# A change to a kernel

A Trainium2 kernel in raw Bass. Each change is traced through the code before it is run; then its result is given, and at the end why.

## The inputs

From the reference program:

~~~python
D_MODEL = 1024
BATCH = 1
SEQ = 256
DEPTH = 2
CTX_LEN = 256
GRID_W = 64
N_EVEN = (DEPTH + 1) // 2
N_ODD = DEPTH // 2
N_MOD = 6
NORM_EPS = 1e-6
D_LRU = D_MODEL // 2
LRU_HEADS = 8
LRU_HEAD_DIM = D_LRU // LRU_HEADS
LRU_CONV_W = 4
LRU_C = 8.0
D_CONV = D_MODEL // 2
CONF_WIDTH = 31
EVEN_IN = 2 * D_LRU + 2 * D_CONV
EVEN_OUT = D_LRU + D_CONV
HEAD_DIM = 128
N_Q_HEADS = D_MODEL // HEAD_DIM
N_KV_HEADS = 2
GQA_GROUP = N_Q_HEADS // N_KV_HEADS
ROT_AXIS_DIM = HEAD_DIM // 2
ROPE_THETA = 10000.0
Q_BLOCK = 128
ODD_IN = (N_Q_HEADS + 2 * N_KV_HEADS) * HEAD_DIM
N_EXPERTS = 16
N_GROUPS = 4
EXPERTS_PER_GROUP = N_EXPERTS // N_GROUPS
TOP_K = 2
D_EXPERT = D_MODEL // 2
kernel_name = 'hybrid_rglru_conformer_gqa_moe_dit'
~~~

The reference program's inputs, by name, type and shape:

~~~text
x: float32 [1, 256, 1024]
c: float32 [1, 1024]
ctx: float32 [1, 256, 1024]
c_ctx: float32 [1024]
ada_w: float32 [2, 1024, 6144]
ada_b: float32 [2, 6144]
norm_mix_g: float32 [2, 1024]
norm_ffn_g: float32 [2, 1024]
ev_w_in: float32 [1, 1024, 2048]
ev_w_out: float32 [1, 1024, 1024]
lru_conv_w: float32 [1, 4, 512]
lru_conv_b: float32 [1, 512]
lru_w_r: float32 [1, 2, 8, 64, 64]
lru_b_r: float32 [1, 2, 8, 64]
lru_w_i: float32 [1, 2, 8, 64, 64]
lru_b_i: float32 [1, 2, 8, 64]
lru_lambda: float32 [1, 2, 512]
cf_dw_w: float32 [1, 31, 512]
cf_dw_b: float32 [1, 512]
cf_ln_g: float32 [1, 512]
cf_ln_b: float32 [1, 512]
at_w_qkv: float32 [1, 1024, 1536]
at_w_out: float32 [1, 1024, 1024]
at_q_norm_g: float32 [1, 128]
at_k_norm_g: float32 [1, 128]
router_w: float32 [1024, 16]
router_bias: float32 [16]
exp_w_gate: float32 [2, 16, 1024, 512]
exp_w_up: float32 [2, 16, 1024, 512]
exp_w_down: float32 [2, 16, 512, 1024]
final_norm_g: float32 [1024]
~~~

## The kernel

This version passes the check below. Parts that the changes do not touch are left out, as marked.

~~~python
from contextlib import ExitStack
import numpy as np
import concourse.bass as bass
from concourse import mybir
F32 = mybir.dt.float32
BF16 = mybir.dt.bfloat16
I32 = mybir.dt.int32
ALU = mybir.AluOpType
ACT = mybir.ActivationFunctionType
AX = mybir.AxisListType.X
P = 128
D = 1024
KD = D // P
CTX, SEQ = 256, 256
TOK = CTX + SEQ
NT = TOK // P
CT = CTX // P
NMOD = 6
# ... lines 19 to 22 left out
JT = DL // P
# ... lines 24 to 26 left out
HEADS, KVH, DH = 8, 2, 128
# ... lines 28 to 31 left out
GMAX = 34
MAXT = TOK // MT
C_C, C_CC, C_MIXG, C_CONVB, C_CONVW = 0, 8, 16, 32, 36
# ... lines 35 to 38 left out
SH1, SC1, G1, SH2, SC2, G2 = range(NMOD)
LAT, CON = 0, 1
# ... lines 41 to 44 left out
PRE_SLOT = [3, 4, 5, 2, 0, 1, 2, 3, 4, 5, 3, 4, 5, 3, 0, 1, 2, 4, 3, 1, 5, 2, 4, 3]
# ... lines 46 to 58 left out
ADA_ROUTING = 3
CONV_FIRST = {2: 2, 5: 2, 8: 2, 11: 2}
CONV_AT = {1: 9, 2: 8, 3: 13, 4: 11, 5: 3, 6: 6, 7: 12, 8: 3, 9: 6, 10: 12, 11: 3, 12: 8, 13: 10, 14: 10}
MID_SLOT = [3, 4, 5, 0, 1, 2, 3, 4, 5, 3, 4]
SETS = 3
TRIOS = E // SETS
assert E == SETS * TRIOS + 1
def build(nc, a):
    assert len(PRE) == len(PRE_SLOT) and RING == 6
    pre_n, mid_n = ([slots.count(i) for i in range(3 * SETS)] for slots in (PRE_SLOT, MID_SLOT))
# ... lines 69 to 71 left out
    with ExitStack() as ctx:
        def sb(name, shape, dt=F32):
            return ctx.enter_context(nc.sbuf_tensor(name, shape, dt))
# ... lines 75 to 81 stand in the diff
        ring = sb("weight_ring", [P, RING, 4096])
        x = sb("x", [P, NT, D])
        hT = sb("hT", [P, KD, TOK])
        arena = sb("arena", [P, 15648])
        ident = sb("ident", [P, P])
# ... lines 87 to 96 left out
        epsc = sb("epsc", [P, 1])
# ... lines 98 to 101 left out
        mods = sb("mods", [P, 2, NMOD * KD, 2])
        a1 = sb("a1", [P, 2, KD, 2])
        wbd = sb("wbd", [P, 2, 2, JT, 64])
# ... lines 105 to 114 left out
        gates2 = sb("gates2", [P, 2, NT])
# ... lines 116 to 118 left out
        slot_tab = sb("slot_tab", [P, GMAX, 2])
        slot_cur = sb("slot_cur", [P, 2])
        ctl = sb("ctl", [P, 3, E], I32)
        att = sb("att", [P, 4, 16])
        qk_ss = sb("qk_ss", [P, 2, 24])
        def reg(off, n):
            return arena[:, off:off + n]
        xn = reg(0, 4096).rearrange("p (t d) -> p t d", t=NT)
# ... lines 127 to 131 left out
        xpad = reg(6400, JT * 2 * XP).rearrange("p (j s n) -> p j s n", j=JT, s=2)
        cat = reg(8480, 4096).rearrange("p (k n) -> p k n", k=KD)
        lru = reg(12576, 3072).rearrange("p (b w n) -> p b w n", b=2, w=3)
# ... lines 135 to 141 stand in the diff
        hrow = reg(0, 4096).rearrange("p (t d) -> p t d", t=NT)
        q = reg(4096, 2048).rearrange("p (t n) -> p t n", t=2)
        kv = reg(6144, 2048).rearrange("p (t n) -> p t n", t=NT)
# ... lines 145 to 154 left out
        xg_in = reg(1536, 512)
        actT = reg(2048, 256).rearrange("p (c n) -> p c n", c=2)
        y_sb = reg(2304, 512)
# ... lines 158 to 163 stand in the diff
        used = [sem(f"chunk_used{i}") for i in range(RING)]
# ... lines 165 to 167 left out
        s_part, s_col, s_red = sem("ada_partials"), sem("ada_transposed"), sem("ada_summed")
        s_mods = sem("mods_ready")
        s_ss = [sem(f"squares{i}") for i in range(5)]
        s_xn = [sem(f"xn_ready{i}") for i in range(2)]
        s_xT = [sem(f"xn_transposed{i}") for i in range(2)]
        s_hTd = [sem(f"hT_even{i}") for i in range(2)]
        s_hTa = [sem(f"hT_odd{i}") for i in range(2)]
# ... lines 175 to 177 left out
        s_kd = sem("decay_exp")
# ... lines 179 to 185 stand in the diff
        s_res = [sem(f"residual_added{l}") for l in range(2)]
        s_h = [sem(f"h_rows_ready{l}") for l in range(2)]
# ... lines 188 to 197 left out
        s_oh = sem("one_hots")
        s_id = sem("ids")
        s_rt = [sem(f"routed{l}") for l in range(2)]
        s_gt = [sem(f"gate_weights{l}") for l in range(2)]
# ... lines 202 to 213 left out
        s_y = [sem(f"tile_out{l}") for l in range(2)]
        s_yo = sem("tile_out_stored")
# ... lines 216 to 223 stand in the diff
        s_s, s_m, s_p, s_on = sem("score_product"), sem("score_max"), sem("prob_exp"), sem("head_out_scaled")
# ... lines 225 to 251 left out
        def toks(l):
# ... lines 253 to 259 stand in the diff
        def mask_b(l):
            n = len(toks(l))
            return rt(l, 0, 32).bitcast(BF16)[:, 0:16 * n].rearrange("p (t e) -> p t e", t=n)
        def oh_slot(l):
            n = len(toks(l))
            if l:
                return rt(l, 64, 512)[:, 0:2 * n * P].rearrange("p (i s) -> p i s", s=P)
            return rt(l, 64, 512).bitcast(BF16)[:, 0:2 * n * P].rearrange("p (i s) -> p i s", s=P)
        def oh_tile(l):
            n = len(toks(l))
            if l:
                return rt(l, 576, 408)[:, 0:2 * n * 3 * GMAX].rearrange("p (i w g) -> p i w g", w=3, g=GMAX)
            return rt(l, 576, 272).bitcast(BF16)[:, 0:2 * n * 2 * GMAX].rearrange("p (i w g) -> p i w g", w=2, g=GMAX)
        def score_sb(l):
# ... lines 274 to 279 stand in the diff
        @block.sync
        def _(sp):
            for i, (kind, l, c) in enumerate(PRE):
                slot = PRE_SLOT[i]
                if PRE_COUNT[i] > 1:
                    sp.wait_ge(used[slot], PRE_COUNT[i] - 1)
                sp.dma_start(wide(slot), chunk_src(kind, l, c)).then_inc(landed[slot], 16)
            def load(l, e, b, m):
                slot = 3 * b + m
                w = [a["exp_w_gate"][l], a["exp_w_up"][l], a["exp_w_down"][l]][m].rearrange("e (k p) n -> e p k n", p=P)
                sp.dma_start(deep(slot) if m == 2 else wide(slot), w[e]).then_inc(landed[slot], 16)
# ... lines 291 to 303 left out
            def experts(l):
# ... lines 305 to 315 left out
                else:
# ... lines 317 to 319 left out
                    sp.wait_ge(s_qkv, NT + 4)
                    load(l, 2, 2, 2)
                    sp.wait_ge(s_pt, 2 * HEADS)
                    sp.wait_ge(s_o, 2 * HEADS)
# ... lines 324 to 327 left out
                        load(l, 1, 1, m)
# ... lines 329 to 334 stand in the diff
                        end = sp.value_load(ctl[0:1, 2, bass.ds(trio * SETS + (b - SETS), 1)], min_val=1, max_val=32)
                        load_expert(l, trio * SETS + b, b, lambda m: expert_done(l, end, m), trio)
                end = sp.value_load(ctl[0:1, 2, E - 1 - SETS:E - SETS], min_val=1, max_val=32)
# ... lines 338 to 340 left out
            count = list(pre_n)
            for (kind, l, c), slot in zip(MID, MID_SLOT):
                if count[slot] == pre_n[slot]:
# ... lines 344 to 350 stand in the diff
            experts(1)
            for i in range(SEQ // P):
                sp.wait_ge(s_fin, i + 1)
                sp.dma_start(a["out"][0, P * i:P * i + P, :], fin[:, i, :]).then_inc(s_out, 16)
            sp.wait_ge(s_out, 16 * SEQ // P)
        @block.tensor
        def _(pe):
            mm = nc.tensor.matmul
            tr = nc.tensor.transpose
# ... lines 360 to 365 left out
            state = {"chunk": 0, "ada": 0}
# ... lines 367 to 391 left out
            def ada_columns(bank=7):
                n = state["ada"] - 1
                pe.wait_ge(s_part, n + 1)
                if n:
                    pe.wait_ge(s_red, n)
# ... lines 397 to 422 stand in the diff
                if j == 0:
                    slots[part] = early_chunk("in", 0, IN_CHUNK[part])
                slot = slots[part]
                if m >= 4:
                    before, jb = STEPS[m - 4]
                    pe.wait_ge(evac[before], (jb + 1) * (1 + (before == XA)))
                for k in range(KD):
                    if m == 0:
                        columns_ready(0, k)
                    last = mm(ps[:, m % 4, :], wide(slot)[:, k, P * j:P * j + P], hT[:, k, :],
                              start=(k == 0), stop=(k == KD - 1))
                last.then_inc(s_in, 1)
                if m - 1 in ADA_AFTER:
                    ada_columns()
# ... lines 437 to 441 left out
                if m in UNIT_AT:
# ... lines 443 to 449 left out
                    for g in range(2):
                        for hf in (0, 64):
# ... lines 452 to 465 stand in the diff
                    slot = early_chunk("out0", 0, c) if first else next_chunk()
# ... lines 467 to 515 left out
            def router(l):
                n = len(toks(l))
                def logits(i0, i1, count):
# ... lines 519 to 524 left out
                    pe.wait_ge(s_rpe[l], count)
                    pe.wait_ge(s_red, state["ada"])
# ... lines 527 to 530 left out
                rows_transpose(l, n - 1)
# ... lines 532 to 537 stand in the diff
                   skip_group_check=True)
# ... lines 539 to 548 left out
                pe.wait_ge(s_oh, l + 1)
                for i in range(2 * n):
                    last = mm(ps[:, 4, 0:(2 + l) * GMAX], oh_slot(l)[:, i, :], oh_tile(l)[:, i, :, :].rearrange("p w g -> p (w g)"),
                              start=(i == 0), stop=(i == 2 * n - 1))
# ... lines 553 to 560 stand in the diff
                        pe.wait_ge(s_xg0, 16 * l + 16)
                    else:
                        pe.wait_ge(s_xg[l], count + (-1))
# ... lines 564 to 573 left out
            def moe(l):
# ... lines 575 to 578 left out
                if l:
                    pe.wait_ge(s_gt[1], 1)
                    for bank in range(4, 8):
                        half = 512 * (bank % 2)
# ... lines 583 to 585 left out
                def tiles_of(trio, b, first, end):
# ... lines 587 to 589 left out
                    with pe.Fori(first, end) as g:
# ... lines 591 to 598 left out
                        def act_transpose(c):
                            pe.wait_ge(s_ac[l], g * 2 + (c + 1))
                            dst = ps[:, 1, 256 + P * c:256 + P * c + P] if l else ps[:, 3 + 3 * c, 0:P]
# ... lines 602 to 638 left out
                if l:
                    pe.wait_ge(s_y[l], end + 1)
                    pe.wait_ge(s_spr, end + 1)
                    combine_tile()
# ... lines 643 to 666 stand in the diff
                c, i = un // 2, un % 2
                bank = QT_BANK[un]
# ... lines 669 to 679 left out
            pe.wait_ge(s_red, state["ada"])
            for un in range(4):
# ... lines 682 to 684 left out
                for k in range(KD):
                    if un == 2 and k == 3:
                        transpose_heads(0)
# ... lines 688 to 694 stand in the diff
                last.then_inc(s_qkv, 1)
# ... lines 696 to 698 left out
                if un == 1:
                    pe.wait_ge(s_qkve, NT)
                    pe.wait_ge(s_qn, 1)
                    for kh in range(KVH):
# ... lines 703 to 709 stand in the diff
            pe.wait_ge(s_qn, 4)
# ... lines 711 to 750 left out
        def _(dve):
# ... lines 752 to 757 left out
            def link(ins):
                dve.wait_ge(s_dve, mark(ins))
# ... lines 760 to 769 left out
            dve.sem_inc(s_pc, 1)
            def normalise(l, dst=None):
                invert(rstd[:, l, :])
                for t in range(NT):
                    v.tensor_scalar(xn[:, t, :], x[:, t, :], rstd[:, l, t:t + 1], None, ALU.mult).then_inc(s_xn[l], 1)
            def modulate_columns(l):
                for k in range(0, KD, 2):
                    dve.wait_ge(s_xT[l], k + 1)
                    for vv, lo in ((CON, 0), (LAT, CTX)):
# ... lines 779 to 784 stand in the diff
            def sum_columns(count, bank=7):
                for _ in range(count):
                    n = ada[0]
# ... lines 788 to 790 left out
                    v.tensor_reduce(mods[:, l, 4 * c:4 * c + 4, :],
                                    ps[:, bank, :].rearrange("p (i g m) -> p i m g", i=4, g=4)[:, :, 0:2, :], AX,
                                    ALU.add).then_inc(s_red, 1)
            def add_bias(l, c0, c1):
                dve.wait_ge(s_red, ada[0])
# ... lines 796 to 913 left out
            def add_residual(l, tiles, bc_of, after):
                n_t = len(tiles)
                for c in range(2):
                    for i, t in enumerate(tiles):
# ... lines 918 to 922 left out
                        tmp = junk[:, 512 * (m % 2):512 * (m % 2) + 512]
# ... lines 924 to 927 left out
            def moe_norm(l, i, gain, shift):
# ... lines 929 to 933 left out
                v.tensor_tensor(hrow[:, t - CT * l, :], hrow[:, t - CT * l, :], (mb, mb1)[l][shift], ALU.add).then_inc(s_h[l], 1)
            dve.wait_ge(s_fill, 32)
            def after_residual(c, i):
                if c == 0 and i == 0 or 4 * c + i - 1 in ADA_DURING:
                    sum_columns(1)
                if c:
# ... lines 940 to 945 stand in the diff
                w = E * n
# ... lines 947 to 953 stand in the diff
                    b4, e4 = (z.rearrange("p (m i j) -> p m i j", i=4, j=4) for z in (before, equal))
                    vj = src.unsqueeze(2).to_broadcast([P, m, 4, 4])
                    vi = src.unsqueeze(3).to_broadcast([P, m, 4, 4])
# ... lines 957 to 1007 left out
                def choice_gates():
# ... lines 1009 to 1013 left out
                    for c in range(2):
                        link(v.tensor_tensor(e4[:, c, :, :], val3, hl3[:, c, :].unsqueeze(2).to_broadcast([P, n, E]), ALU.is_equal))
# ... lines 1016 to 1022 stand in the diff
                link(v.tensor_tensor(d3, starts, hl.unsqueeze(2).to_broadcast([P, m, GMAX]), ALU.is_le))
# ... lines 1024 to 1036 left out
                link(v.tensor_tensor(oh_slot(l), s_.unsqueeze(2).to_broadcast([P, m, P]),
                                     iota_s[:, :].unsqueeze(1).to_broadcast([P, m, P]), ALU.is_equal))
                dve.sem_inc(s_oh, 1)
# ... lines 1040 to 1046 stand in the diff
                dve.sem_inc(s_rt[l], 1)
                if l:
                    link(v.tensor_scalar(slot_tab[:, :, 0], ids, 0.5, pcol[:, 3:4], ALU.mult, ALU.subtract))
# ... lines 1050 to 1069 stand in the diff
                    dve.wait_ge(s_gu[l], g * 2 + 3)
                    for c in range(2):
                        v.tensor_tensor(act_in[:, P * c:P * c + P], act_sl[:, P * c:P * c + P], ps[:, 2, P * c:P * c + P],
                                        ALU.mult).then_inc(s_ac[l], 1)
                    if l:
# ... lines 1075 to 1081 left out
                        v.tensor_tensor(y_sb, ps[:, 3, :], mb[1][:, 0:512], ALU.mult).then_inc(s_y[l], 1)
                    else:
                        dve.wait_ge(s_at[l], g * 2 + 1)
# ... lines 1085 to 1106 stand in the diff
            route(0)
# ... lines 1108 to 1118 stand in the diff
                if t >= 1:
# ... lines 1120 to 1122 left out
            dve.sem_inc(s_mods, 1)
# ... lines 1124 to 1173 left out
            scale = float(DH) ** -0.5
# ... lines 1175 to 1212 left out
        def _(act):
# ... lines 1214 to 1235 left out
            def squares(row, which, tiles, after=None):
                for i, t in enumerate(tiles):
# ... lines 1238 to 1241 left out
                    at = i if which == 4 else t
# ... lines 1243 to 1250 left out
            ada = [0]
            def ada_read(bank=6):
                n = ada[0]
                slot, count = ADA_AT[n]
                act.wait_ge(used[slot], count)
                if n >= 2:
                    act.wait_ge(s_col, n - 1)
                s.activation(ada_part[:, n % 2, :], ps[:, bank, :], ACT.Copy).then_inc(s_part, 1)
                ada[0] += 1
            for n in range(4):
                ada_read()
            def modulate_columns(l):
                for k in range(1, KD, 2):
                    act.wait_ge(s_xT[l], k + 1)
                    for vv, lo in ((CON, 0), (LAT, CTX)):
# ... lines 1266 to 1271 stand in the diff
            s.activation(lam_t[:, 0, :], lam_t[:, 0, :], ACT.Exp, scale=-1.0).then_inc(s_act, 1)
# ... lines 1273 to 1300 left out
            for m, (part, j) in enumerate(STEPS):
                act.wait_ge(s_in, m + 1)
                bank = ps[:, m % 4, :]
# ... lines 1304 to 1307 left out
                elif part == XA:
# ... lines 1309 to 1311 left out
                    s.activation(u[:, j, :], bank, ACT.Identity, scale=par[:, wc:wc + 1],
                                 bias=par[:, C_CONVB + j:C_CONVB + j + 1]).then_inc(s_xa, 1)
                elif part == GA:
                    act.wait_ge(s_sq1, 2 * j + 2)
                    s.activation(u[:, j, :], bank, ACT.Gelu_apprx_tanh).then_inc(s_ga, 1)
# ... lines 1317 to 1320 left out
                if m in UNIT_AT:
# ... lines 1322 to 1328 stand in the diff
                s.activation(hT[:, j, :], cat[:, JT + j, :], ACT.Square).then_inc(s_sqc, 1)
            ada_read()
            act.wait_ge(s_var, 1)
            rms(ln_r, ps[:, 5, :], 1.0)
            for j in range(JT):
# ... lines 1334 to 1343 stand in the diff
                if l and i:
                    act.wait_ge(s_rp[l], i)
                at = 0 if l else P * i
                s.activation(h_cols[l][:, :, at:at + P].rearrange("p (b k) n -> p b k n", b=2),
                             ps[:, 4:6, :].rearrange("p b (k n) -> p b k n", k=4), ACT.Copy).then_inc(s_h2[l], 1)
# ... lines 1349 to 1364 left out
            def router(l):
                n = len(toks(l))
                for count, (i0, i1) in enumerate(((0, n - 1), (n - 1, n))):
                    if count:
                        rows_columns(l, n - 1)
                        s.activation(att[:, 3, 0:1], epsc[:, 0:1], ACT.Sigmoid)
                    act.wait_ge(s_rp[l], count + 1)
                    s.activation(ada_part[:, 0, P * i0:P * i1], ps[:, 6, P * i0:P * i1], ACT.Copy).then_inc(s_rpe[l], 1)
# ... lines 1373 to 1380 stand in the diff
                def tile_columns(count):
                    act.wait_ge(s_xt[l], count + 1)
                    s.activation(xgT.rearrange("p k n -> p (k n)"), ps[:, 0, :], ACT.Copy).then_inc(s_xgT[l], 1)
                if not l:
                    act.sem_inc(s_yo, 16)
                tile_columns(1)
                with act.Fori(0, total) as g:
# ... lines 1388 to 1390 left out
                    if not l:
                        act.wait_ge(s_y[0], g + 2)
                        rows = y_dram.rearrange("(g s) (h n) -> g h s n", s=MT, h=2)
                        for hf in range(2):
# ... lines 1395 to 1423 stand in the diff
            s.activation(sq_big[:, 0:1024].rearrange("p (t n) -> p t n", t=NT), kv[:, :, 0:KVH * DH], ACT.Square).then_inc(s_sq, 1)
            act.wait_ge(s_qss, 1)
            rms(qk_ss[:, 0, 0:8], qk_ss[:, 0, 0:8], DH)
            def query_columns(un):
                c, i = un // 2, un % 2
                act.wait_ge(s_qkT, 2 + un + 1)
                s.activation(qT[:, 4 * c:4 * c + 4, P * i:P * i + P], ps[:, QT_BANK[un], :].rearrange("p (h n) -> p h n", h=4),
                             ACT.Copy).then_inc(s_qkTe, 1)
# ... lines 1432 to 1439 left out
            scale = float(DH) ** -0.5
            def prob_exp(n):
# ... lines 1442 to 1444 left out
                s.activation(prob[:, n % 2, :], ps[:, SCORE_BANK[n % 3], :], ACT.Exp, scale=scale, bias=att[:, 0, n:n + 1],
                             accum_out=att[:, 1, n:n + 1]).then_inc(s_p, 1)
            def prob_columns(n):
# ... lines 1448 to 1450 left out
                s.activation(pT[:, n % 2, :, :], ps[:, 2 + n % 2, :].rearrange("p (k n) -> p k n", k=NT),
                             ACT.Copy).then_inc(s_pte, 1)
# ... lines 1453 to 1455 left out
            query_rms(1)
# ... lines 1457 to 1463 stand in the diff
            query_rms(2)
# ... lines 1465 to 1486 left out
        def _(pool):
            g = nc.gpsimd
            step = [0]
            def link(ins):
                step[0] += 1
                ins.then_inc(s_pool, 1)
                pool.wait_ge(s_pool, step[0])
# ... lines 1494 to 1530 left out
            g.dma_start(rbias[:, :], a["router_bias"].unsqueeze(0).to_broadcast([P, E])).then_inc(s_aux, 16)
            g.dma_start(qg[:, :], a["at_q_norm_g"].to_broadcast([P, DH])).then_inc(s_aux, 16)
            g.dma_start(kg[:, :], a["at_k_norm_g"].to_broadcast([P, DH])).then_inc(s_aux, 16)
# ... lines 1534 to 1538 left out
                            x[:, :, :]).then_inc(s_fill, 16)
# ... lines 1540 to 1546 stand in the diff
            row_in(mb[1], mod_dram[0][LAT, 0], s_g1)
# ... lines 1548 to 1552 left out
            def moe(l):
                tiles = toks(l)
                n = len(tiles)
                for i, t in enumerate(tiles):
                    pool.wait_ge(s_h[l], i + 1)
                    g.dma_start(h_dram[l][P * i:P * i + P, :], hrow[:, t - CT * l, :]).then_inc(s_hst[l], 16)
# ... lines 1559 to 1564 stand in the diff
                for k, dst, ready in ((0, xg, s_xg0), (1, xg_in, s_xgs[l])):
                    g.indirect_dma_start(dst, None, halves, bass.IndirectOffsetOnAxis(gidx[:, k:k + 1], 0)).then_inc(ready, 16)
                total = pool.value_load(ctl[0:1, 2, E - 1:E], min_val=E, max_val=32)
                if l:
                    pool.wait_ge(s_gt[1], 1)
                    g.dma_start(fing, a["final_norm_g"].unsqueeze(0).to_broadcast([P, D])).then_inc(s_aux, 16)
# ... lines 1571 to 1574 left out
                with pool.Fori(0, total + 0) as k:
# ... lines 1576 to 1585 left out
                    pool.sem_inc(s_pool, 1)
                    start()
                pool.wait_ge(s_xgs[l], total * 16 + 16)
                pool.sem_inc(s_pool, 1)
            def expert_rows():
                total = pool.value_load(ctl[0:1, 2, E - 1:E], min_val=E, max_val=32)
                pool.wait_ge(s_yo, total * 32 + 16)
                pool.sem_inc(s_pool, 1)
                for i in range(NT):
# ... lines 1595 to 1609 stand in the diff
            row_in(mb1[3], mod_dram[1][1], s_nr)
# ... lines 1611 to 1613 left out
QT_BANK = (2, 3, 3, 3)
ADA_AT = ([(PRE_SLOT[i], PRE_COUNT[i]) for i, (kind, _, _) in enumerate(PRE) if kind == "ada"] +
# ... lines 1616 to 1621 left out
def rope_table():
    grid_w, half = 64, 64
# ... lines 1624 to 1643 left out
~~~

## The check

Each version is built for the chip and then run in the instruction-level simulator with its race detector on. The run must end, and the outputs must be finite and agree with the reference within bounds. A version can fail by a data race, a semaphore race, a deadlock, NaN or inf, wrong values, a read of memory that it has not written, or a refusal by the build. The simulator fills memory that was never written with NaN and refuses most reads of bytes that still belong to an earlier tile.

## Change 1, to the kernel above

~~~diff
--- before.py
+++ after.py
@@ -75,7 +75,7 @@
         def sem(name):
             return ctx.enter_context(nc.semaphore(name))
         h_dram = [nc.dram_tensor(f"h_rows{l}", [(TOK, SEQ)[l], D], F32, kind="Internal").ap() for l in range(2)]
-        mod_dram = [nc.dram_tensor("mod_rows0", [2, 3, D], F32, kind="Internal").ap(),
+        mod_dram = [nc.dram_tensor("mod_rows0", [2, 4, D], F32, kind="Internal").ap(),
                     nc.dram_tensor("mod_rows1", [4, D], F32, kind="Internal").ap()]
         y_dram = nc.dram_tensor("y_rows", [32 * MT, D], F32, kind="Internal").ap()
         ps = ctx.enter_context(nc.psum_tensor("ps", [P, 8, 512], F32))
@@ -135,7 +135,8 @@
         prow = reg(8480, 3 * P).rearrange("p (i n) -> p i n", i=3)
         mb = [reg(12576, D), reg(13600, D), reg(4096, D), reg(5120, D), reg(6144, D), reg(7168, D)]
         junk = reg(14624, 1024)
-        mod_rows = [reg(1536, 2 * P)[0:24, :], junk[0:32, 0:P]]
+        mod_rows = [reg(1536, 2 * P)[0:24, :], junk[0:8, 0:2 * P], junk[0:32, 0:P]]
+        g2_diff, g2_lat, g2_mat = reg(12576, 512), reg(13088, 512), reg(13600, 512)
         mb1 = [mb[0], mb[1], x[:, 0, :], x[:, 1, :]]
         h_cols = [hT, mb[1].rearrange("p (k n) -> p k n", k=KD)]
         sq_row = [reg(3072, 1024), ada_part.rearrange("p b n -> p (b n)")]
@@ -158,6 +159,7 @@
         yg = reg(4096, 8192).rearrange("p (c t d) -> p c t d", c=2, t=NT)
         fin = reg(4096, 2048).rearrange("p (t d) -> p t d", t=2)
         fing = reg(12576, D)
+        oh_wide = wbd.rearrange("p g d j o -> p (g d j o)").rearrange("p (i s) -> p i s", i=2 * NT)
         after_lru = wbd.rearrange("p g d j o -> p (g d j o)")
         iota_tok, spread = after_lru[:, 0:SEQ], after_lru[:, SEQ:2 * SEQ]
         landed = [sem(f"chunk_landed{i}") for i in range(3 * SETS)]
@@ -179,7 +181,7 @@
         s_cvd = sem("conv_vector")
         s_mean, s_xc, s_sqc, s_var, s_nrm, s_cat = (sem("ln_mean"), sem("ln_centred"), sem("ln_squares"), sem("ln_var"),
                                                     sem("ln_scaled"), sem("mix_ready"))
-        s_bcm, s_bc = sem("broadcast_product"), sem("broadcast_ready")
+        s_wide, s_cg, s_g2m = sem("slots_widened"), sem("slot_columns_read"), sem("gate_matrix")
         s_modT, s_mrow = sem("mods_transposed"), sem("mod_rows_read")
         s_mst, s_g1, s_nr, s_g2 = sem("mod_rows_stored"), sem("mixer_gate_in"), sem("norm_rows_in"), sem("moe_gate_in")
         s_op = [sem(f"out_product{l}") for l in range(2)]
@@ -216,8 +218,6 @@
         s_yg = [sem(f"expert_rows_in{t}") for t in range(NT)]
         s_cur, s_spr, s_cb = sem("slot_column"), sem("spread_matrix"), sem("tile_combined")
         s_x2 = sem("moe_added")
-        s_xp = sem("moe_added_pool")
-        s_yw, s_yt = sem("first_choice_weighted"), sem("choices_summed")
         s_qkv, s_qkve, s_sq, s_qn = sem("qkv_product"), sem("qkv_read"), sem("qk_squares"), sem("qk_roped")
         s_qss = sem("qk_sums")
         s_qkT, s_qkTe = sem("qk_transposed"), sem("qk_columns")
@@ -253,7 +253,6 @@
             return list(range(NT)) if l == 0 else list(range(CT, NT))
         def cond_of(t):
             return CON if t < CT else LAT
-        BC = [(CON, 0), (LAT, 1)]
         RT = (8192, 2048)
         def rt(l, off, n):
             return reg(RT[l] + off, n)
@@ -274,6 +273,8 @@
             return rt(l, (848, 984)[l], 64)[:, 0:E * len(toks(l))]
         def logit_sb(l):
             return rt(l, (912, 1048)[l], 64)[:, 0:E * len(toks(l))]
+        OH_GATE = 3600
+        oh_gate = rt(0, OH_GATE, 2 * NT * GMAX).rearrange("p (i g) -> p i g", g=GMAX)
         def summed(i):
             return ps[:, 4 + 2 * i:6 + 2 * i, :].rearrange("p b n -> p (b n)")
         block = ctx.enter_context(nc.Block())
@@ -329,6 +330,7 @@
                 sp.wait_ge(s_gt[l], 1)
                 if l == 0:
                     sp.wait_ge(s_xg0, 16)
+                    sp.wait_ge(s_id, 2)
                     load(l, 2, 2, 1)
                 with sp.Fori(1, TRIOS) as trio:
                     for b in range(SETS):
@@ -344,7 +346,7 @@
                     expert_done(0, ends[slot // 3], slot % 3)
                 else:
                     sp.wait_ge(used[slot], count[slot])
-                if sum(count) - sum(pre_n) == 3:
+                if sum(count) - sum(pre_n) == 4:
                     sp.wait_ge(s_yg[NT - 1], 32)
                 count[slot] += 1
                 sp.dma_start(wide(slot), chunk_src(kind, l, c)).then_inc(landed[slot], 16)
@@ -397,26 +399,35 @@
                 for i in range(4):
                     last = tr(ps[:, bank, P * i:P * i + P], ada_part[:, n % 2, P * i:P * i + P], ident[:, :])
                 last.then_inc(s_col, 1)
-            def xn_transposes(l, k0=0, k1=KD):
-                pe.wait_ge(s_xn[l], NT)
+            def xn_transposes(k0, k1):
+                pe.wait_ge(s_xn[0], NT)
                 for k in range(k0, k1):
                     if k == 5:
                         pe.wait_ge(s_part, state["ada"])
                     if k == 6:
                         pe.wait_ge(s_red, state["ada"])
-                        if l:
-                            pe.wait_ge(s_bc, 2)
                     for t in range(NT):
                         last = tr(ps[:, k, P * t:P * t + P], xn[:, t, P * k:P * k + P], ident[:, :])
-                    last.then_inc(s_xT[l], 1)
-            def columns_ready(l, k):
-                pe.wait_ge(s_hTa[l] if k % 2 else s_hTd[l], k // 2 + 1)
+                    last.then_inc(s_xT[0], 1)
+            def half_transposes(half):
+                pe.wait_ge(s_xn[1], CT * (half + 1))
+                for k in range(KD):
+                    if k == 2 and not half:
+                        pe.wait_ge(s_part, state["ada"])
+                    if k == 6 and not half:
+                        pe.wait_ge(s_red, state["ada"])
+                    for t in range(CT):
+                        at = 256 * (k % 2) + P * t
+                        last = tr(ps[:, 4 + k // 2, at:at + P], xn[:, CT * half + t, P * k:P * k + P], ident[:, :])
+                    last.then_inc(s_xT[1], 1)
+            def columns_ready(l, k, half=0):
+                pe.wait_ge(s_hTa[l] if k % 2 else s_hTd[l], k // 2 + 1 + 4 * half)
             for n in range(4):
                 if n == 3:
-                    xn_transposes(0, 0, 6)
+                    xn_transposes(0, 6)
                 ada_product()
                 ada_columns()
-            xn_transposes(0, 6, KD)
+            xn_transposes(6, KD)
             evac = {GATE: s_sg, VAL: s_v, XA: s_xa, GA: s_ga}
             slots = {}
             for m, (part, j) in enumerate(STEPS):
@@ -452,14 +463,6 @@
                             last = mm(ps[hf:hf + 64, 4 + g, :], wbd[hf:hf + 64, g, d, jj, :], u[hf:hf + 64, jj, :],
                                       start=True, stop=True)
                     last.then_inc(s_gm, 1)
-            def broadcast(n):
-                v = BC[n][0]
-                if n:
-                    pe.wait_ge(s_bc, n)
-                for k in range(KD):
-                    last = tr(ps[:, 6 + k // 4, P * (k % 4):P * (k % 4) + P],
-                              mods[:, 0, 8 * G2 + k, v:v + 1].to_broadcast([P, P]), ident[:, :])
-                last.then_inc(s_bcm, 1)
             def project(l, tiles, lhs, first=False, between=lambda c, i: None):
                 n_t = len(tiles)
                 for c in range(2):
@@ -532,6 +535,10 @@
                 logits(n - 1, n, 2)
                 if l == 0:
                     ada_product(0)
+                    pe.wait_ge(s_mods, 3)
+                    for v in (LAT, CON):
+                        last = tr(ps[0:8, 2, P * v:P * v + P], mods[:, 0, 8 * G2:8 * G2 + 8, v], ident[:, :])
+                    last.then_inc(s_modT, 1)
                 pe.wait_ge(s_mask, l + 1)
                 mk = mask_b(l)
                 mm(ps[:, 4, 0:E * n], trib[:, :], mk.rearrange("p t e -> p (t e)"), start=True, stop=(n == 1),
@@ -553,8 +560,14 @@
                 last.then_inc(s_id, 1)
                 if l == 0:
                     ada_columns(3)
+                    pe.wait_ge(s_mrow, 2)
                     ada_product(2)
                     ada_columns(3)
+                    pe.wait_ge(s_wide, 1)
+                    pe.wait_ge(s_gt[0], 1)
+                    for i in range(2 * n):
+                        last = mm(ps[:, 5, 0:GMAX], oh_wide[:, i, :], oh_gate[:, i, :], start=(i == 0), stop=(i == 2 * n - 1))
+                    last.then_inc(s_id, 1)
             def tile_transposes(l, count, k0, k1):
                 if k0 == 0:
                     if isinstance(count, int):
@@ -643,24 +656,28 @@
                 for i in range(3 * SETS):
                     seen[i] += moe_n[i]
             router(0)
-            broadcast(0)
-            broadcast(1)
             moe(0)
             for _ in range(3):
                 ada_product(5)
                 ada_columns(7)
-            xn_transposes(1)
+            half_transposes(0)
             slot = next_chunk()
             for t in range(NT):
                 for k in range(KD):
-                    if t == 0:
-                        columns_ready(1, k)
+                    if t % CT == 0:
+                        columns_ready(1, k, t // CT)
                     last = mm(ps[:, t, :], hT[:, k, P * t:P * t + P], wide(slot)[:, k, :], start=(k == 0), stop=(k == KD - 1))
                 last.then_inc(s_qkv, 1)
-                if t >= 1:
+                if t == 0:
+                    half_transposes(1)
+                if t >= 2:
                     ada_columns(7)
-                if t < 3:
+                if t:
+                    if t == 1:
+                        columns_ready(1, KD - 2, 1)
+                        columns_ready(1, KD - 1, 1)
                     ada_product(5)
+            ada_columns(7)
             pe.wait_ge(s_qkv, NT)
             pe.sem_inc(used[slot], 1)
             def transpose_heads(un):
@@ -688,7 +705,7 @@
                     if un == 3 and k == 3:
                         pe.wait_ge(s_qkTe, 4)
                         scores(0)
-                        pe.wait_ge(s_mrow, 2)
+                        pe.wait_ge(s_mrow, 3)
                         scores(1)
                     last = mm(ps[:, 4 + un, :], hT[:, k, P * (CT + i):P * (CT + i) + P], wide(slot)[:, k, :],
                               start=(k == 0), stop=(k == KD - 1), skip_group_check=True)
@@ -703,7 +720,7 @@
                         for t in range(NT):
                             last = tr(ps[:, 2 + kh, P * t:P * t + P], kv[:, t, DH * kh:DH * kh + DH], ident[:, :])
                         last.then_inc(s_qkT, 1)
-                    pe.wait_ge(s_mods, 4)
+                    pe.wait_ge(s_mods, 5)
                     tr(ps[0:32, 1, 0:P], mods[:, 1, 8 * G1:8 * (G2 + 1), LAT], ident[:, :]).then_inc(s_modT, 1)
                 if un == 2:
                     transpose_heads(1)
@@ -779,6 +796,12 @@
                         last = v.tensor_scalar(hT[:, k, lo:lo + 256], ps[:, k, lo:lo + 256], a1[:, l, k, vv:vv + 1],
                                                mods[:, l, 8 * SH1 + k, vv:vv + 1], ALU.mult, ALU.add)
                     last.then_inc(s_hTd[l], 1)
+            def modulate_half(half):
+                vv = (CON, LAT)[half]
+                for k in range(0, KD, 2):
+                    dve.wait_ge(s_xT[1], KD * half + k + 1)
+                    v.tensor_scalar(hT[:, k, CTX * half:CTX * half + 256], ps[:, 4 + k // 2, 0:256], a1[:, 1, k, vv:vv + 1],
+                                    mods[:, 1, 8 * SH1 + k, vv:vv + 1], ALU.mult, ALU.add).then_inc(s_hTd[1], 1)
             dve.wait_ge(s_x, 32)
             normalise(0)
             ada = [0]
@@ -940,6 +963,7 @@
                     moe_norm(0, i, *((2, 3) if i < CT else (4, 5)))
             add_residual(0, range(NT), lambda t: 0 if cond_of(t) == CON else 1, after_residual)
             link(add_bias(0, 10, 12))
+            dve.sem_inc(s_mods, 1)
             def route(l):
                 tiles = toks(l)
                 n = len(tiles)
@@ -947,7 +971,7 @@
                 at = [(976, 1112)[l]]
                 def tmp(size):
                     at[0] += size
-                    assert RT[l] + at[0] <= (12288, 4096)[l]
+                    assert at[0] <= (OH_GATE, 2048)[l]
                     return rt(l, at[0] - size, size)
                 def ranks(src, m):
                     before, equal, out = tmp(m * 16), tmp(m * 16), tmp(m * 4)
@@ -1016,7 +1040,7 @@
                         link(v.tensor_tensor(e4[:, c, :, :], e4[:, c, :, :], w3, ALU.mult))
                         link(v.tensor_reduce(gates2[:, c, 0:n], e4[:, c, :, :], AX, ALU.add))
                 m = 2 * n
-                d_ = rt(l, 64, m * GMAX) if l else tmp(m * GMAX)
+                d_ = rt(l, 64, m * GMAX) if l else rt(0, OH_GATE, m * GMAX)
                 in_, s_, t64 = tmp(m * GMAX), tmp(m), tmp(m)
                 d3, i3 = (z.rearrange("p (i g) -> p i g", i=m) for z in (d_, in_))
                 starts = iota_g[:, :].unsqueeze(1).to_broadcast([P, m, GMAX])
@@ -1040,7 +1064,7 @@
                 if not l:
                     v.tensor_copy(row_i[:, :, 0:n], hl3)
                     sum_columns(1, 3)
-                dve.wait_ge(s_id, l + 1)
+                dve.wait_ge(s_id, 1 + 2 * l)
                 ids = tmp(GMAX)
                 link(v.tensor_scalar(ids, ps[:, 4, GMAX:2 * GMAX], 2.0 * P, pcol[:, 2:3], ALU.mult, ALU.add))
                 link(v.tensor_tensor(gidx[:, :], ps[:, 4, 0:GMAX], ids, ALU.add))
@@ -1050,20 +1074,29 @@
                     link(v.scalar_tensor_tensor(slot_tab[:, :, 0], ps[:, 4, 0:GMAX], 0.5, slot_tab[:, :, 0], ALU.mult, ALU.add))
                     link(v.tensor_copy(slot_tab[:, :, 1], ps[:, 4, 2 * GMAX:3 * GMAX]))
                 else:
+                    v.tensor_scalar(slot_tab[:, :, 0], ps[:, 4, GMAX:2 * GMAX], CT - 0.5, None, ALU.is_lt)
                     sum_columns(1, 3)
                     choice_gates()
+                    for c in range(2):
+                        last = v.tensor_tensor(oh_gate[:, n * c:n * c + n, :], i3[:, n * c:n * c + n, :],
+                                               gates2[:, c, 0:n].unsqueeze(2).to_broadcast([P, n, GMAX]), ALU.mult)
+                        link(last)
                 dve.sem_inc(s_gt[l], 1)
                 if l == 0:
                     sum_columns(1, 3)
                     link(add_bias(1, 0, 6))
                     dve.sem_inc(s_mods, 1)
                     link(gain(a1[:, 1, :, :], 1, SC1, C_MIXG + 8))
+                    dve.wait_ge(s_id, 2)
+                    link(v.tensor_copy(slot_tab[:, :, 1], ps[:, 5, 0:GMAX]))
+                    dve.wait_ge(s_g2, 64)
+                    link(v.tensor_tensor(g2_diff, g2_diff, g2_lat, ALU.subtract))
             def moe(l):
                 total = dve.value_load(ctl[0:1, 2, E - 1:E], min_val=E, max_val=32)
                 dve.sem_inc(s_y[l], 1)
                 if l:
                     dve.sem_inc(s_spr, 1)
-                    dve.wait_ge(s_g2, 16)
+                    dve.wait_ge(s_g2, 80)
                     link(v.tensor_copy(mb[1][64:128, 0:512], mb[1][64:128, 512:1024]))
                 with dve.Fori(0, total) as g:
                     dve.wait_ge(s_sl[l], g + 1)
@@ -1085,22 +1118,18 @@
                         v.tensor_copy(actT[:, 0, :], ps[:, 3, 0:P]).then_inc(s_aT[l], 1)
                         dve.wait_ge(s_at[l], g * 2 + 2)
                         v.tensor_copy(actT[:, 1, :], ps[:, 6, 0:P]).then_inc(s_aT[l], 1)
+                        v.tensor_copy(slot_cur[:, :], slot_tab[:, g, :]).then_inc(s_cg, 1)
+                        dve.wait_ge(s_cg, g + 1)
+                        v.scalar_tensor_tensor(g2_mat, g2_diff, slot_cur[:, 0:1], g2_lat, ALU.mult, ALU.add).then_inc(s_g2m, 1)
+                        dve.wait_ge(s_g2m, g + 1)
                         dve.wait_ge(s_dn[l], g + 1)
                         dve.wait_ge(s_yo, g * 32 + 16)
-                        v.tensor_copy(y_sb, ps[:, 4, :]).then_inc(s_y[l], 1)
+                        v.scalar_tensor_tensor(y_sb, ps[:, 4, :], slot_cur[:, 1:2], g2_mat, ALU.mult, ALU.mult).then_inc(s_y[l], 1)
                 return total
-            def combine(i, g, n_bc):
-                t = i
-                y0, y1 = yg[:, 0, i, :], yg[:, 1, i, :]
+            def combine(i):
                 dve.wait_ge(s_yg[i], 32)
-                dve.wait_ge(s_yw, i + 1)
-                link(v.scalar_tensor_tensor(y0, y1, gates2[:, 1, i:i + 1], y0, ALU.mult, ALU.add))
-                dve.wait_ge(s_bc, n_bc)
-                link(v.tensor_tensor(y0, y0, mb[g], ALU.mult))
-                if i % 2 == 0:
-                    dve.sem_inc(s_yt, 1)
-                else:
-                    v.tensor_tensor(x[:, t, :], x[:, t, :], y0, ALU.add).then_inc(s_x2, 1)
+                link(v.tensor_tensor(x[:, i, :], x[:, i, :], yg[:, 0, i, :], ALU.add))
+                v.tensor_tensor(x[:, i, :], x[:, i, :], yg[:, 1, i, :], ALU.add).then_inc(s_x2, 1)
             def normalise_tile(t):
                 invert(rstd[:, 1, t:t + 1])
                 v.tensor_scalar(xn[:, t, :], x[:, t, :], rstd[:, 1, t:t + 1], None, ALU.mult).then_inc(s_xn[1], 1)
@@ -1108,11 +1137,12 @@
             moe(0)
             sum_columns(3)
             for i in range(NT):
-                combine(i, *((0, 1) if i < CT else (1, 2)))
+                combine(i)
                 if i:
                     normalise_tile(i - 1)
+            modulate_half(0)
             normalise_tile(NT - 1)
-            modulate_columns(1)
+            modulate_half(1)
             for t in range(NT):
                 dve.wait_ge(s_qkv, t + 1)
                 v.tensor_copy(kv[:, t, :], ps[:, t, :]).then_inc(s_qkve, 1)
@@ -1266,6 +1296,12 @@
                         last = s.activation(hT[:, k, lo:lo + 256], ps[:, k, lo:lo + 256], ACT.Identity,
                                             scale=a1[:, l, k, vv:vv + 1], bias=mods[:, l, 8 * SH1 + k, vv:vv + 1])
                     last.then_inc(s_hTa[l], 1)
+            def modulate_half(half):
+                vv = (CON, LAT)[half]
+                for k in range(1, KD, 2):
+                    act.wait_ge(s_xT[1], KD * half + k + 1)
+                    s.activation(hT[:, k, CTX * half:CTX * half + 256], ps[:, 4 + k // 2, 256:512], ACT.Identity,
+                                 scale=a1[:, 1, k, vv:vv + 1], bias=mods[:, 1, 8 * SH1 + k, vv:vv + 1]).then_inc(s_hTa[1], 1)
             act.wait_ge(s_mods, 1)
             modulate_columns(0)
             act.wait_ge(s_kd, 1)
@@ -1322,7 +1358,7 @@
                     coefficients(UNIT_AT[m])
             def mod_rows_read(l, bank):
                 act.wait_ge(s_modT, l + 1)
-                s.activation(mod_rows[l], ps[0:(24, 32)[l], bank, 0:P * (2 - l)], ACT.Copy).then_inc(s_mrow, 1)
+                s.activation(mod_rows[l], ps[0:(24, 8, 32)[l], bank, 0:(2 * P, 2 * P, P)[l]], ACT.Copy).then_inc(s_mrow, 1)
             mod_rows_read(0, 5)
             for j in range(JT):
                 act.wait_ge(s_xc, j + 1)
@@ -1334,10 +1370,6 @@
                 act.wait_ge(s_nrm, j + 1)
                 s.activation(cat[:, JT + j, :], cat[:, JT + j, :], ACT.Silu,
                              bias=par[:, C_LNB + j:C_LNB + j + 1]).then_inc(s_cat, 1)
-            def read_broadcast(n):
-                act.wait_ge(s_h[0], NT)
-                act.wait_ge(s_bcm, n + 1)
-                s.activation(mb[BC[n][1]].rearrange("p (b n) -> p b n", b=2), ps[:, 6:8, :], ACT.Copy).then_inc(s_bc, 1)
             def rows_columns(l, i):
                 t = toks(l)[i]
                 act.wait_ge(s_h2m[l], i + 1)
@@ -1373,8 +1405,12 @@
                 act.wait_ge(s_ls, l + 1)
                 s.activation(score_sb(l), logit_sb(l), ACT.Sigmoid).then_inc(s_sc, 1)
                 if l == 0:
-                    for i in range(ADA_ROUTING):
-                        ada_read(i)
+                    ada_read(0)
+                    mod_rows_read(1, 2)
+                    ada_read(1)
+                    act.wait_ge(s_oh, 1)
+                    s.activation(oh_wide, oh_slot(0), ACT.Copy).then_inc(s_wide, 1)
+                    ada_read(2)
             def moe(l):
                 act.wait_ge(s_rt[l], 1)
                 total = act.value_load(ctl[0:1, 2, E - 1:E], min_val=E, max_val=32)
@@ -1395,29 +1431,22 @@
                             act.dma_start(rows[g, hf], y_sb[64 * hf:64 * hf + 64, :]).then_inc(s_yo, 16)
                 return total
             router(0)
-            read_broadcast(0)
-            read_broadcast(1)
             moe(0)
-            def weight(i):
-                act.wait_ge(s_yg[i], 32)
-                s.activation(yg[:, 0, i, :], yg[:, 0, i, :], ACT.Copy, scale=gates2[:, 0, i:i + 1]).then_inc(s_yw, 1)
             def next_rms(l, i):
                 if not l:
-                    act.wait_ge(s_x2 if i % 2 else s_xp, i // 2 + 1)
+                    act.wait_ge(s_x2, i + 1)
                 if i:
                     act.wait_ge(s_ss[2 + 2 * l], i)
                 s.activation(junk, summed(i) if l else x[:, i, :], ACT.Square, accum_out=ss[:, 1, i:i + 1]).then_inc(s_ss[2 + 2 * l], 1)
                 rms(rstd[:, 1, i:i + 1], ss[:, 1, i:i + 1], D, 2 + 2 * l, i + 1)
             for _ in range(3):
                 ada_read(5)
-            for i in range(NT):
-                weight(i)
-                if i == 0:
-                    s.activation(att[:, 3, 1:2], epsc[:, 0:1], ACT.Sqrt)
-                if i:
-                    next_rms(0, i - 1)
+            s.activation(att[:, 3, 1:2], epsc[:, 0:1], ACT.Sqrt)
+            for i in range(NT - 1):
+                next_rms(0, i)
+            modulate_half(0)
             next_rms(0, NT - 1)
-            modulate_columns(1)
+            modulate_half(1)
             for _ in range(3):
                 ada_read(5)
             act.wait_ge(s_qkve, NT)
@@ -1457,7 +1486,7 @@
             for kh in range(KVH):
                 act.wait_ge(s_qkT, kh + 1)
                 s.activation(kT[:, kh, :], ps[:, 2 + kh, :], ACT.Copy).then_inc(s_qkTe, 1)
-            mod_rows_read(1, 1)
+            mod_rows_read(2, 1)
             query_columns(0)
             query_squares(2)
             query_columns(1)
@@ -1540,7 +1569,7 @@
             def row_in(dst, src, done):
                 g.dma_start(dst, src.unsqueeze(0).to_broadcast([P, D])).then_inc(done, 16)
             pool.wait_ge(s_mrow, 1)
-            g.dma_start(mod_dram[0].rearrange("v i (k n) -> (i k) v n", n=P), mod_rows[0].rearrange("p (v n) -> p v n", v=2)).then_inc(s_mst, 16)
+            g.dma_start(mod_dram[0][:, 0:3].rearrange("v i (k n) -> (i k) v n", n=P), mod_rows[0].rearrange("p (v n) -> p v n", v=2)).then_inc(s_mst, 16)
             pool.wait_ge(s_mst, 16)
             pool.wait_ge(s_scan, JT)
             row_in(mb[0], mod_dram[0][CON, 0], s_g1)
@@ -1559,6 +1588,15 @@
                 if l:
                     pool.wait_ge(s_rp[l], n)
                     row_in(mb1[1], mod_dram[1][3], s_g2)
+                else:
+                    pool.wait_ge(s_mrow, 2)
+                    g.dma_start(mod_dram[0][:, 3].rearrange("v (k n) -> k v n", n=P),
+                                mod_rows[1].rearrange("p (v n) -> p v n", v=2)).then_inc(s_mst, 16)
+                    pool.wait_ge(s_mst, 32)
+                    for dst, c in ((g2_diff, CON), (g2_lat, LAT)):
+                        for hf in range(2):
+                            g.dma_start(dst[64 * hf:64 * hf + 64, :],
+                                        mod_dram[0][c, 3, 512 * hf:512 * hf + 512].unsqueeze(0).to_broadcast([64, 512])).then_inc(s_g2, 16)
                 pool.wait_ge(s_rt[l], 1)
                 pool.wait_ge(s_hst[l], 16 * n)
                 halves = h_dram[l].rearrange("t (h n) -> (t h) n", h=2)
@@ -1595,15 +1633,12 @@
                     for c in range(2):
                         g.indirect_dma_start(yg[:, c, i, :], None, y_dram,
                                              bass.IndirectOffsetOnAxis(row_i[:, c, i:i + 1], 0)).then_inc(s_yg[i], 16)
-                for i in range(0, NT, 2):
-                    pool.wait_ge(s_yt, i // 2 + 1)
-                    g.tensor_tensor(x[:, i, :], x[:, i, :], yg[:, 0, i, :], ALU.add).then_inc(s_xp, 1)
             moe(0)
             expert_rows()
             link(g.iota(iota_tok, [[1, SEQ]], base=0, channel_multiplier=0, **kw))
-            pool.wait_ge(s_mrow, 2)
-            g.dma_start(mod_dram[1].rearrange("i (k n) -> (i k) n", n=P), mod_rows[1]).then_inc(s_mst, 16)
-            pool.wait_ge(s_mst, 32)
+            pool.wait_ge(s_mrow, 3)
+            g.dma_start(mod_dram[1].rearrange("i (k n) -> (i k) n", n=P), mod_rows[2]).then_inc(s_mst, 16)
+            pool.wait_ge(s_mst, 48)
             pool.wait_ge(s_qn, 5)
             row_in(mb1[0], mod_dram[1][0], s_g1)
             row_in(mb1[2], mod_dram[1][2], s_nr)
~~~

### Trace

1. Hunks in order.
- `mod_dram[0]` grows to [2,4,D].
- `mod_rows` gains `junk[0:8, 0:2*P]`; `g2_diff`, `g2_lat` overlay `mb[0]`; `g2_mat` overlays `mb[1]`.
- `oh_wide` [P,8,128] overlays `wbd`.
- Semaphores: `s_wide`, `s_cg`, `s_g2m` added; `s_bcm`, `s_bc`, `s_xp`, `s_yw`, `s_yt` removed.
- `oh_gate` = `rt(0, 3600, 272)`.
- SP: waits `s_id` 2; the `s_yg` wait moves from MID load 3 to load 4.
- PE: `half_transposes` into banks 4–7; `broadcast` removed; G2 transposes into bank 2; gate product into bank 5; kv loop reordered; counts raised.
- DVE: `modulate_half`; extra `s_mods`; `d_` moves; `slot_tab`, `oh_gate`, `g2_diff` written; gating moves into the loop; `combine` becomes two adds.
- ACT: `modulate_half`, three `mod_rows_read`, `oh_wide` copy; `weight` removed.
- Pool: G2 round trip through DRAM; counts raised; adds removed.

2. Semaphore counts.
- `s_mods`: the old PE wait of 4 becomes 5 with one increment added. The new wait of 3 matches only if two increments precede `link(add_bias(0, 10, 12))`. Those lines are left out.
- `s_modT`: `mod_rows_read(1, 2)` waits 2, the new transposes; `mod_rows_read(2, 1)` waits 3.
- `s_mrow`: 2 is the G2 read, 3 the layer-1 read, as PE and Pool use them.
- `s_id`: 1, 2 (gate product), 3 (layer 1); `1 + 2 * l` gives 1 and 3.
- `s_mst`: 16, 32, 48, each waited before the next store is issued.
- `s_g2`: four DMAs give 64, the full total; the layer-1 row gives 80.
The printed counts agree.

3. Can routing deadlock? PE: `ada_product(0)`, wait `s_mods` 3, transposes, id product, `ada_columns(3)`, wait `s_mrow` 2, `ada_product(2)`, `ada_columns(3)`, wait `s_wide`, wait `s_gt[0]`. ACT supplies `s_mrow` 2 and `s_wide` without needing the gate product. DVE raises `s_gt[0]` after its second `sum_columns(1, 3)`, fed by the `ada_columns(3)` ahead of the `s_mrow` wait. DVE's later `s_g2` 64 needs Pool, which needs `s_h[0]` and `s_mrow` 2 only. No cycle forms.

4. Routing banks. Bank 2 is read by `mod_rows_read(1, 2)` and rewritten by `ada_product(2)` behind `pe.wait_ge(s_mrow, 2)`. Bank 5 was read by `rows_columns`; ACT's `s_wide` increment comes later on the same queue and PE waits for it. DVE copies bank 5 into `slot_tab` before its loop, whose `s_ac` increments gate PE's later work; the first bank-5 write in `moe` is left out. The new read of bank 4 precedes the `link`ed ops ahead of `s_gt[0]`.

5. Space and overlays. `oh_gate` lies at 8192+3600 = 11792 to 12064, under 12288. `wbd` holds 2·2·4·64 = 1024 floats, which is 8×128. `oh_gate` overwrites `d3` after `i3` and `s_` are formed on DVE. It lies inside `yg` (4096–12288), written only after `s_yo` reaches its total. `oh_slot(0)` lies at 8256; if the slot of `load(l, 2, 2, 1)` overlays it, the new `s_id` 2 wait covers both the ACT copy and the product. `g2_diff` overwrites `mb[0]`, read in `add_residual` before `moe_norm` raises `s_h[0]` to 4, which Pool waits for. `mod_rows[1]` in `junk` is written after `s_ls`, downstream of the residual.

6. Loop values. `slot_tab[:, :, 0]` is 1 where the token tile index is below 1.5, the context tiles. `g2_mat` = (CON−LAT)·flag + LAT, with column half `hf` on partitions 64·hf, matching `rows[g, hf]`. Trip g: the copy raises `s_cg` to g+1, `g2_mat` raises `s_g2m` to g+1, both waited. Trip g+1 rewrites `slot_cur` after the `s_sl` wait. Operands: one PSUM input, SBUF inputs from partition 0, fp32 product with N = 34. Whether both partition halves of bank 5 carry the gate depends on `s_` and `iota_s`, left out.

7. The `s_yg` move. MID_SLOT[3] = 0 now loads without `s_yg` 32, and MID_SLOT[4] = 1 waits for it. An SBUF ring load does not touch `yg` by any printed line; `wide` is left out.

8. Layer-1 transposes: which banks does each reader share? `half_transposes` writes `ps[:, 4 + k // 2, at:at + P]` with `at = 256 * (k % 2) + P * t`. So k = 0 fills bank 4 columns 0–255 and raises `s_xT[1]` to 1; k = 1 fills bank 4 columns 256–511 and raises it to 2. The loop has no wait between k = 0 and k = 1; its only waits are at k = 2 and k = 6.

9. DVE `modulate_half(0)`, k = 0: `dve.wait_ge(s_xT[1], KD * half + k + 1)` waits 1, then reads `ps[:, 4, 0:256]` on 128 partitions. At value 1 the k = 1 transposes into bank 4 may be in flight, and nothing orders them against this read. The same holds for k = 2, 4, 6 (waits 3, 5, 7; banks 5, 6, 7), and for half 1 (waits 9, 11, 13, 15).

10. ACT `modulate_half(0)`, k = 1 waits `s_xT[1]` 2 and reads `ps[:, 4, 256:512]`. Is it ordered with DVE's read of the same bank? ACT never waits on `s_hTd[1]` and DVE never waits on `s_hTa[1]`. Ahead of it ACT runs `next_rms(0, 2)`, waiting `s_x2` 3; DVE's `modulate_half(0)` follows `normalise_tile(2)`, whose `invert` needs that ACT result. That orders DVE's read after `next_rms(0, 2)`, not after ACT's bank reads, which come later in ACT's queue. Both engines then walk banks 4 to 7 together. The Trainium skill, "PSUM — Partial Sum Buffer", states that any two engines on one bank and quadrant collide, reads against reads and disjoint columns included, and that guarding must go by bank. The old `modulate_columns` gave each k its own bank. This is an unordered bank conflict in all eight pairs.

11. Half 1 overwriting half 0. In the kv loop at t = 0, `columns_ready(1, k, 0)` waits `s_hTd` and `s_hTa` up to 4 before `half_transposes(1)`. At t = 1 both waits of 3+1+4 = 8 precede `ada_product(5)`; `ada_columns(7)` starts at t = 2. ADA calls remain three and three. `half_transposes(1)` needs `s_xn[1]` 4, raised after DVE's `modulate_half(0)` and ACT's `next_rms(0, 3)`, neither dependent on half 1's transposes, so no cycle arises.

12. Removed waits. `weight` carried ACT's `s_yg` waits; `next_rms` now waits `s_x2` i+1, raised four times by `combine`, which itself waits `s_yg[i]` 32. `s_bc` guarded banks 6–7 and `mb`, whose broadcast use is gone. The two adds are joined by `link`.

13. Weighing. Counts, overlays and values close as far as printed. The missing order in steps 9 and 10 exists on every schedule: PE write against DVE read, and DVE read against ACT read, in bank 4 first. The bytes are disjoint, so a check that tracked only bytes would let the version through with right values; the check counts a PSUM bank conflict as a data race. The forecast is a bank conflict at the layer-1 half transposes.

Verdict before the run: it fails with a data race (chance of passing: 42 in 100).

### Result

The version failed with a data race.

~~~text
PsumBankConflict: PSUM bank conflict (core 0): DVE READ(ps) and the earlier PE WRITE(ps) both use PSUM bank 4, partitions 0-31, and nothing orders them: the earlier instruction is PE instruction #1665 and engine DVE is only synchronized with PE instructions through #1663.
Prior Instruction I-1705 :  PE Matmult out=[dt.float32@ps_set+2432:[[4096, 128], [1, 128]]] in=[dt.float32@ident_set:[[128, 128], [1, 128]], dt.float32@arena_set+1152:[[15648, 128], [1, 128]]] start_tensor_calc=True stop_tensor_calc=True is_transpose=True tile_size=(128, 128) tile_position=(0, 0)  update:S[xn_transposed1]++1
Current Instruction I-3490 : DVE TensorScalarPtr wait:S[xn_transposed1]>=1 out=[dt.float32@hT_set:[[4096, 128], [1, 256]]] in=[dt.float32@ps_set+2048:[[4096, 128], [1, 256]], dt.float32@a1_set+17:[[32, 128], [1, 1]], dt.float32@mods_set+97:[[192, 128], [1, 1]]] op0=AluOpType.mult reverse0=False op1=AluOpType.add reverse1=False apply_transpose=False is_tensor_scalar_addr=False is_scalar_tensor_tensor=False is_tensor_tensor_scan=False negate_second_output=False  update:S[hT_even1]++1
~~~

## Trying a fix

Step 9 found this race: PE #1665 writes +2432, bank 4 column 384 (k = 1, t = 1), while DVE, admitted by `xn_transposed1` 1, reads +2048. The repair here is to complete each bank's pair before DVE reads, and to order ACT's read too, by step 10.

~~~diff
--- before.py
+++ after.py
@@ -800,5 +800,5 @@
                 vv = (CON, LAT)[half]
                 for k in range(0, KD, 2):
-                    dve.wait_ge(s_xT[1], KD * half + k + 1)
+                    dve.wait_ge(s_xT[1], KD * half + k + 2)
                     v.tensor_scalar(hT[:, k, CTX * half:CTX * half + 256], ps[:, 4 + k // 2, 0:256], a1[:, 1, k, vv:vv + 1],
                                     mods[:, 1, 8 * SH1 + k, vv:vv + 1], ALU.mult, ALU.add).then_inc(s_hTd[1], 1)
@@ -1301,4 +1301,5 @@
                 for k in range(1, KD, 2):
                     act.wait_ge(s_xT[1], KD * half + k + 1)
+                    act.wait_ge(s_hTd[1], 4 * half + k // 2 + 1)
                     s.activation(hT[:, k, CTX * half:CTX * half + 256], ps[:, 4 + k // 2, 256:512], ACT.Identity,
                                  scale=a1[:, 1, k, vv:vv + 1], bias=mods[:, 1, 8 * SH1 + k, vv:vv + 1]).then_inc(s_hTa[1], 1)
~~~

DVE now waits for 2, 4, 6, 8, then 10 to 16, the last of 16 increments; ACT reads each bank after DVE's increments 1 to 8. DVE's half 0 needs only `next_rms(0, 2)`, already behind ACT, so no cycle forms. PE's rewrites already wait for both readers. The main risk is a second fault in the new routing or gating, partly on left-out lines. Chance of passing: 80 in 100.

The patched version passed the check.

The pass confirms the patch as a whole (not run on a chip); neither hunk was tried alone, so the ACT wait is not proven separately. It cures the fault and adds only the order that two readers of one bank need, giving up DVE's and ACT's overlap within a bank. The forecast's "DVE's half 0 needs only `next_rms(0, 2)`" is too narrow: it also waits for PE's `s_xT[1]`.

## Why change 1 failed

The rule comes from the Trainium skill, "PSUM — Partial Sum Buffer": two engines on one bank and quadrant at the same time collide even on disjoint columns, reads against reads included. On a chip an overlap raises `PSUM_COLLISION` and can give the reader wrong data. Before the change, layer 1's `modulate_columns` read each k from a bank of its own, so a count per k covered every write there, and DVE and ACT shared no bank.

The trace in hindsight. Steps 8 and 9 decided it, and the run named the pair of instructions that they predicted. Step 10's read-against-read conflict was not reached by the failing run; the patched version orders those reads, but that wait was not tested alone. The message settles step 13's doubt: the detector tracks banks, not only bytes. Steps 2 (`s_mods`), 4, 5, 6 and 7 rested on left-out lines, and step 10 on the body of `invert`. The patched version changes none of the routing, gating or `s_yg` code, so the doubts in steps 2 and 4 to 7 close for the simulator only.

To carry over. When a change packs several PE results into one PSUM bank, check that every PE write into a bank and quadrant that the reader reads is ordered before or after that read, not only the writes to the columns it reads. Check also that VectorE's and ScalarE's accesses to one bank and quadrant, reads included, are ordered by waits, directly or through another engine.
